# Two-layer conditioned trunk: gated convolution, differential attention, grouped mixture of experts

A Trainium2 kernel in Tile, and a series of changes to it. Each change is traced through the code, then its result is given.

The kernel runs a gated convolution layer and an expert layer, then projects keys and values, runs differential attention and a second expert layer, and normalises the result. All large weights form one list, `stream`, which `upto` loads through `nc.sync` into the `NW` slots of `wp`; `W` loads on demand, and `prepare` splits weights into high and low parts until `LA` items, counted from the current one, are ready. Activations live in `bigp`, half-width temporaries in `p2k`, and matmul results in eight PSUM banks of `acc`. Modulation products run on TensorE or, through `step` and `tick`, on VectorE between other work. Semaphores are generated from the tile accesses, and a tile takes its slot at its first write and gives it back after its last access, so the order of the code decides which tiles are live together.

## The inputs

The reference program's inputs, by name, type and shape:

~~~text
x: float32 [1, 256, 1024]
c: float32 [1, 1024]
mod_w: float32 [2, 1024, 6144]
mod_b: float32 [2, 6144]
norm_mix_g: float32 [2, 1024]
norm_ffn_g: float32 [2, 1024]
conv_in_w: float32 [1, 1024, 3072]
conv_w: float32 [1, 3, 1024]
conv_b: float32 [1, 1024]
conv_out_w: float32 [1, 1024, 1024]
kv_mod_w: float32 [1024, 2048]
kv_mod_b: float32 [2048]
kv_norm_g: float32 [1024]
kv_w: float32 [1024, 2048]
q_w: float32 [1, 1024, 1024]
lam_q1: float32 [1, 64]
lam_k1: float32 [1, 64]
lam_q2: float32 [1, 64]
lam_k2: float32 [1, 64]
subln_g: float32 [1, 128]
o_w: float32 [1, 1024, 1024]
router_group_w: float32 [2, 1024, 4]
router_group_b: float32 [2, 4]
router_exp_w: float32 [2, 1024, 16]
router_exp_b: float32 [2, 16]
exp_w1: float32 [2, 16, 1024, 512]
exp_w3: float32 [2, 16, 1024, 512]
exp_w2: float32 [2, 16, 512, 1024]
final_norm_g: float32 [1024]
~~~

## The kernel

This version passes the check below. Parts that the changes do not touch are left out, as marked.

~~~python
import math
from contextlib import ExitStack
import concourse.bass as bass
import concourse.tile as tile
from concourse import mybir
from concourse._compat import with_exitstack
from concourse.masks import make_identity
F32 = mybir.dt.float32
FR = mybir.dt.float32r
BF16 = mybir.dt.bfloat16
I32 = mybir.dt.int32
ALU = mybir.AluOpType
AF = mybir.ActivationFunctionType
AX = mybir.AxisListType
PSUM = bass.MemoryType.PSUM
D = 1024
S = 256
K = 8
NH = 8
NE = 16
CAP = 64
EPS = 1e-6
LAMBDA_INIT = 0.8 - 0.6 * math.exp(-0.3)
NW = 14
NT = 11
LA = 3
OV = 3, 6
TICK = 2
NG = 4
@with_exitstack
def tile_yoco_trunk(ctx: ExitStack, tc: tile.TileContext,
                    x, c, mod_w, mod_b, norm_mix_g, norm_ffn_g, conv_in_w, conv_w, conv_b,
                    conv_out_w, kv_mod_w, kv_mod_b, kv_norm_g, kv_w, q_w, lam_q1, lam_k1,
                    lam_q2, lam_k2, subln_g, o_w, router_group_w, router_group_b,
                    router_exp_w, router_exp_b, exp_w1, exp_w3, exp_w2, final_norm_g, out):
    nc = tc.nc
    PE, V, A, G = nc.tensor, nc.vector, nc.scalar, nc.gpsimd
    const = ctx.enter_context(tc.tile_pool(name="const", bufs=1))
    wp = ctx.enter_context(tc.tile_pool(name="wp", bufs=NW))
    bigp = ctx.enter_context(tc.tile_pool(name="bigp", bufs=5))
    rowp = ctx.enter_context(tc.tile_pool(name="rowp", bufs=2))
    p2k = ctx.enter_context(tc.tile_pool(name="p2k", bufs=NT))
    p1 = ctx.enter_context(tc.tile_pool(name="p1", bufs=1))
    sm = ctx.enter_context(tc.tile_pool(name="sm", bufs=1))
    acc = ctx.enter_context(tc.tile_pool(name="acc", bufs=8, space=PSUM))
    ctx.enter_context(tc.manual_schedule())
    def ps(name):
        return acc.tile([128, 512], F32, name=name, tag="acc")
    def hi_part(hi, a):
        A.activation(hi, a, AF.Copy)
    def lo_part(eng, lo, a, hi):
        eng.tensor_tensor(lo, a, hi.bitcast(F32), op=ALU.subtract)
    def t2k(name, dt=F32, n=512):
        return p2k.tile([128, n], dt, name=name, tag="t2k")
    def pk(w):
        return w.rearrange("(p k) f -> p k f", p=128)
    def kp(w):
        return w.rearrange("(k p) f -> p k f", p=128)
    def half(h):
        return slice(512 * h, 512 * h + 512)
    stream = []
    def add(*ks, n=2):
        for i in range(n):
            for key, src in ks:
                m = src.shape[1] // n
                stream.append((key, i * m, src[:, i * m:i * m + m]))
    def mod_chunk(l, v, h):
        add((("mod", l, v, h), pk(mod_w[l][:, half(2 * v + h)])))
    def pair(l, n, last=False):
        es = (2 * n, 2 * n + 1)
        add(*((("w1", l, e), pk(exp_w1[l, e])) for e in es))
        add(*((("w3", l, e), pk(exp_w3[l, e])) for e in es), n=4 if last else 2)
        if last:
            for h in range(2):
                add(*((("w2", l, e, h), pk(exp_w2[l, e])[:, :, half(h)]) for e in es), n=2 + 2 * h)
        else:
            add(*((("w2", l, e), pk(exp_w2[l, e])) for e in es))
    for v in range(2):
        for h in range(2):
            mod_chunk(0, v, h)
    CIN = [(blk, j) for j in range(2) for blk in "cvb"]
    for i, (blk, j) in enumerate(CIN):
        s0 = 2 * "bcv".index(blk) + j
        add((("cin", blk, j), pk(conv_in_w[0][:, half(s0)])))
        mod_chunk(0, 2 + i // 2, i % 2)
    for h in range(2):
        add((("cout", h), kp(conv_out_w[0][:, half(h)])))
        mod_chunk(0, 5, h)
    for v in range(2):
        for h in range(2):
            add((("kvm", v, h), pk(kv_mod_w[:, half(2 * v + h)])))
    for n in range(8):
        pair(0, n)
    for h in range(4):
        add((("kv", h), pk(kv_w[:, half(h)])))
        if h < 2:
            mod_chunk(1, 0, h)
            if h == 1:
                mod_chunk(1, 1, 0)
        else:
            mod_chunk(1, (1, 2)[h - 2], (1, 0)[h - 2])
    for h, vs in enumerate((((2, 1),), ((3, 0), (3, 1)))):
        add((("q", h), pk(q_w[0][:, half(h)])))
        for v in vs:
            mod_chunk(1, *v)
    add(*((("o", h), kp(o_w[0][:, half(h)])) for h in range(2)))
    mod_chunk(1, 4, 0)
    mod_chunk(1, 4, 1)
    mod_chunk(1, 5, 0)
    mod_chunk(1, 5, 1)
    for n in range(8):
        pair(1, n, n == 7)
    where, size, tiles = {}, {}, {}
    for i, (key, k0, src) in enumerate(stream):
        where[key, k0] = i
        size[key] = src.shape[1]
    nxt = [0]
    part = [None, 2048]
    def upto(n):
        while nxt[0] < min(n, len(stream)):
            key, k0, src = stream[nxt[0]]
            kn, fn = src.shape[1:]
            if kn * fn < 2048:
                if part[1] == 2048:
                    part[:] = [wp.tile([128, 2048], F32, name="w"), 0]
                w = part[0][:, part[1]:part[1] + kn * fn].rearrange("p (n f) -> p n f", n=kn)
                part[1] += kn * fn
            else:
                w = wp.tile([128, kn, fn], F32, name="w")
            nc.sync.dma_start(w, src)
            tiles[key, k0] = w
            nxt[0] += 1
    def W(key, k, n=1):
        k0 = k - k % size[key]
        upto(where[key, k0] + 1)
        w = tiles[key, k0]
        return w[:, k - k0, :] if n == 1 else w[:, k - k0:k - k0 + n, :]
    prepared, order = {}, []
    def prepare(n):
        while len(prepared) < min(n, len(order)):
            kk = order[len(prepared)]
            w = W(*kk)
            hi, lo = t2k("whi", FR), t2k("wlo", FR)
            hi_part(hi, w)
            lo_part(V if kk[1] % 4 == 1 and kk[0] not in (("q", 1), ("o", 0), ("o", 1)) else G, lo, w, hi)
            prepared[kk] = hi, lo
    def parts(key, k):
        prepare(order.index((key, k)) + LA)
        return prepared[key, k]
    class Proj:
        def __init__(self, key, xh, xl, across, name):
            self.key, self.xh, self.xl, self.across = key, xh, xl, across
            self.p = [ps(name), ps(name)]
            if across:
                for p in self.p:
                    PE.matmul(p, lhsT=zero.to_broadcast([128, 128]), rhs=zero.to_broadcast([128, 512]),
                              start=True, stop=False)
        def step(self, k, tts=(0, 1)):
            wh, wl = parts(self.key, k)
            xh, xl = self.xh(k), self.xl(k)
            for i, (w, x) in enumerate(((wh, xh), (wh, xl), (wl, xh))):
                first, last = k + i == 0, k + i == K + 1
                if self.across:
                    for b in range(4):
                        PE.matmul(self.p[b // 2][:, 256 * (b % 2):256 * (b % 2) + 256],
                                  lhsT=w[:, 128 * b:128 * b + 128], rhs=x,
                                  start=False, stop=last and b % 2 == 1)
                else:
                    for tt in tts:
                        PE.matmul(self.p[tt], lhsT=x[:, 128 * tt:128 * tt + 128], rhs=w,
                                  start=first, stop=last)
    xs = const.tile([128, 2, D], F32, name="xs")
    for tt in range(2):
        nc.sync.dma_start(xs[:, tt], x[0, 128 * tt:128 * tt + 128, :])
    R = const.tile([42, 512], F32, name="R")
# ... lines 176 to 187 left out
    ident = const.tile([128, 128], F32, name="ident")
    make_identity(nc, ident)
    neghalf = const.tile([128, 16], F32, name="neghalf")
    G.memset(neghalf, -0.5)
    sel4 = const.tile([128, 1], F32, name="sel4")
# ... lines 193 to 195 left out
    zero = const.tile([128, 1], BF16, name="zero")
    G.memset(zero, 0.0)
    ones = const.tile([128, 128], F32, name="ones")
    G.memset(ones, 1.0)
    iot = const.tile([128, 128], F32, name="iot")
    G.iota(iot, pattern=[[1, 128]], base=0, channel_multiplier=0,
           allow_small_or_imprecise_dtypes=True)
    tri = const.tile([128, 128], F32, name="tri")
    G.iota(tri, pattern=[[-1, 128]], base=0, channel_multiplier=1,
           allow_small_or_imprecise_dtypes=True)
    G.tensor_scalar(tri, tri, 0.0, 1.0, op0=ALU.is_lt, op1=ALU.mult)
    low4 = const.tile([128, 4, 4], F32, name="low4")
    G.iota(low4, pattern=[[1, 4], [-1, 4]], base=0, channel_multiplier=0,
           allow_small_or_imprecise_dtypes=True)
    G.tensor_scalar(low4, low4, 0.0, 1.0, op0=ALU.is_gt, op1=ALU.mult)
    tmp = bigp.tile([128, 2048], F32, name="tmp", tag="big")
    C33 = tmp[0:33, 0:128]
    G.dma_start(C33[0:24], conv_w[0].rearrange("w (k p) -> (w k) p", p=128))
    G.dma_start(C33[24:32], conv_b[0].rearrange("(k p) -> k p", p=128))
    G.dma_start(C33[32:33], subln_g)
    rg = tmp[:, 128:192].rearrange("p (l n) -> p l n", l=2)
    re = tmp[:, 192:448].rearrange("p (l n) -> p l n", l=2)
    G.dma_start(rg, router_group_w.rearrange("l (p k) n -> p l (k n)", p=128))
    G.dma_start(re, router_exp_w.rearrange("l (p k) n -> p l (k n)", p=128))
    rb = const.tile([128, 2, 20], F32, name="rb")
    for n0, src in ((0, router_group_b), (4, router_exp_b)):
        n = src.shape[1]
        G.dma_start(rb[:, :, n0:n0 + n], bass.AP(tensor=src.tensor, offset=src.offset,
                                                 ap=[[0, 128], [n, 2], [1, n]]))
    lamv = tmp[:, 512:768].rearrange("p (i n) -> p i n", i=4)
    for i, v in enumerate((lam_q1, lam_k1, lam_q2, lam_k2)):
        G.dma_start(lamv[:, i, :], v.to_broadcast([128, 64]))
    pcol = ps("pcol")
    for k in range(K):
        for h in range(2):
            PE.matmul(pcol[64 * h:64 * h + 64, 21 * k:21 * k + 21], lhsT=R[:, k::8],
                      rhs=ident[0:42, h:42:2], start=True, stop=True)
    Rc = const.tile([128, K, 21], F32, name="Rc")
    V.tensor_copy(Rc, pcol[:, 0:21 * K].rearrange("p (k v) -> p k v", k=K))
    cact = const.tile([128, K], F32, name="cact")
    A.activation(cact, Rc[:, :, 20], AF.Silu)
    rw = const.tile([128, 2, K, 32], F32, name="rw")
    G.memset(rw, 0.0)
    for l in range(2):
        G.tensor_copy(rw[:, l, :, 0:4], rg[:, l].rearrange("p (k n) -> p k n", k=K))
        G.tensor_copy(rw[:, l, :, 4:20], re[:, l].rearrange("p (k n) -> p k n", k=K))
    def gemv_pe(key):
        p = ps("pg")
        for i in range(2):
            for j in range(4):
                PE.matmul(p[32 * j:32 * j + 32], lhsT=cact[:, 4 * i + j:4 * i + j + 1].to_broadcast([128, 32]), rhs=W(key, 4 * i + j),
                          start=i == 0, stop=i == 1)
        g = t2k("gsb")
        A.activation(g, p, AF.Copy)
        return g, sel4
    def gemv_v(key):
        g = t2k("gsb")
        def op(k):
            if k == 0:
                V.tensor_scalar(g, W(key, 0), cact[:, 0:1], None, op0=ALU.mult)
            else:
                V.scalar_tensor_tensor(g, W(key, k), cact[:, k:k + 1], g, op0=ALU.mult, op1=ALU.add)
        def add_bias(r):
            V.scalar_tensor_tensor(g[0:42], R, ident[0:42, r:r + 1], g[0:42], op0=ALU.mult, op1=ALU.add)
        return g, ones[:, 0:1], op, add_bias
    waiting, running, ready = [], [], []
    def step(n):
        for _ in range(n):
            if not running:
                if not waiting:
                    return
                t = waiting.pop(0)
                g, o, op, add_bias = gemv_v(t.next_key())
                ops = [lambda k=k, op=op: op(k) for k in range(K)]
                if isinstance(t, Row):
                    ops.append(lambda r=t.bias(len(t.part)), f=add_bias: f(r))
                running.extend([t, (g, o), ops])
            t, part, ops = running
            ops.pop(0)()
            if not ops:
                t.part.append(part)
                ready.append([t, 0])
                running.clear()
    def finish(age=0):
        while ready and ready[0][1] >= age:
            ready.pop(0)[0].finish()
    def tick(n):
        step(n)
        for t in ready:
            t[1] += 1
        finish(3)
    class Cols:
        def __init__(self, keys):
            self.keys, self.pc = list(keys), None
            self.part = []
        def next_key(self):
            return self.keys[len(self.part)]
        def finish(self):
            if self.pc is None:
                self.pc = sm.tile([128, K], F32, name="pcs", bufs=4)
                self.h = 0
            g, s = self.part[self.h]
            p = ps("pc")
            rng = slice(64 * self.h, 64 * self.h + 64)
            for k in range(K):
                PE.matmul(p[rng, k:k + 1], lhsT=g[:, k::8], rhs=s, start=True, stop=True)
            V.tensor_copy(self.pc[rng], p[rng, 0:K])
            self.h += 1
    class Row:
        def __init__(self, l, v):
            self.l, self.v = l, v
            self.row = rowp.tile([128, D], F32, name="row")
            self.part, self.h = [], 0
        def next_key(self):
            return "mod", self.l, self.v, len(self.part)
        def bias(self, h):
            return 12 * self.l + 2 * self.v + h
        def finish(self):
            g, s = self.part[self.h]
            p = ps("pr")
            if s is sel4:
                row_bias(p, self.bias(self.h), start=True, stop=False)
            PE.matmul(p, lhsT=s.to_broadcast([128, 128]), rhs=g, start=s is not sel4, stop=True)
            A.activation(self.row[:, half(self.h)], p, AF.Copy)
            self.h += 1
    def pe_start(task):
        task.part.append(gemv_pe(task.next_key()))
    def at_once(task):
        pe_start(task)
        task.finish()
    def mod_cols(l, v):
        return Cols([("mod", l, v, h) for h in range(2)])
    def shift_scale(prefix, csh, csc, v, gidx):
        sh = const.tile([128, K], F32, name=prefix + "sh")
        V.tensor_add(sh, csh.pc, Rc[:, :, v])
        gsc = const.tile([128, K], F32, name=prefix + "gs")
        V.scalar_tensor_tensor(gsc, csc.pc, 1.0, Rc[:, :, v + 1], op0=ALU.add, op1=ALU.add)
        V.tensor_mul(gsc, gsc, Rc[:, :, gidx])
        return sh, gsc
    def row_bias(p, r, **kw):
        PE.matmul(p, lhsT=ident[0:42, r:r + 1].to_broadcast([42, 128]), rhs=R, **kw)
    class Norm:
        def __init__(self):
            self.ss = sm.tile([128, 2, 2], F32, name="ss", bufs=2)
        def square(self, tt, h):
            A.activation(t2k("sq"), xs[:, tt, half(h)], AF.Square, accum_out=self.ss[:, tt, h:h + 1])
        def rstd(self):
            ms = sm.tile([128, 2], F32, name="ms", bufs=2)
            V.tensor_add(ms, self.ss[:, :, 0], self.ss[:, :, 1])
            V.tensor_scalar(ms, ms, 1.0 / D, EPS, op0=ALU.mult, op1=ALU.add)
            rstd = sm.tile([128, 2], F32, name="rstd", bufs=2)
            G.tensor_tensor(rstd, ms, neghalf[:, 0:2], op=ALU.pow)
            return rstd
        def apply(self):
            rstd = self.rstd()
            xn = bigp.tile([128, 2, D], F32, name="xn", tag="big")
            V.tensor_scalar(xn[:, 0], xs[:, 0], rstd[:, 0:1], None, op0=ALU.mult)
            A.activation(xn[:, 1], xs[:, 1], AF.Copy, scale=rstd[:, 1:2])
            return xn
    def transposed(xn, k2):
        p = ps("ph")
        for kk in range(2):
            for tt in range(2):
                PE.transpose(p[:, 256 * kk + 128 * tt:256 * kk + 128 * tt + 128],
                             xn[:, tt, 2 * k2 + kk::8], ident)
        return p
    def pairs(p):
        return p.rearrange("p (k t) -> p k t", k=2)
    def modulate(h, mod, k, on_v, src=None):
        sh, gsc = mod
        src = h if src is None else src
        if on_v:
            V.tensor_scalar(h, src, gsc[:, k:k + 1], sh[:, k:k + 1], op0=ALU.mult, op1=ALU.add)
        else:
            A.activation(h, src, AF.Identity, scale=gsc[:, k:k + 1], bias=sh[:, k:k + 1])
    def split(xh, xl, x, eng):
        hi_part(xh, x)
        lo_part(eng, xl, x, xh)
    def route(l, hT, fill):
# ... lines 375 to 379 left out
        lq = p2k.tile([128, S], F32, name="lq", tag="t2k")
# ... lines 381 to 385 left out
        lg = sm.tile([128, 2, 20], F32, name="lg")
# ... lines 387 to 392 left out
        ahead = p1.tile(b4, F32, name="ahead", tag="ohc", bufs=4)
        tie = p1.tile(b4, F32, name="tie", tag="ohc", bufs=4)
# ... lines 395 to 398 left out
        rank = sm.tile([128, 2, 20], F32, name="rank")
        V.tensor_reduce(rank.rearrange("p t (g e) -> p (t g) e", e=4), ahead, axis=AX.X, op=ALU.add)
        ohg = sm.tile([128, 2, 4], F32, name="ohg")
        V.tensor_scalar(ohg, rank[:, :, 0:4], 1.0, None, op0=ALU.is_lt)
        sel = sm.tile([128, 3, NE], F32, name="sel")
# ... lines 404 to 413 left out
        m5 = sm.tile([128, 10, 1], F32, name="m5")
        V.tensor_reduce(m5, r4, axis=AX.X, op=ALU.max)
        ex = sm.tile([128, 2, 20], F32, name="ex")
# ... lines 417 to 421 left out
        posm = sm.tile([128, 2, NE], F32, name="posm")
# ... lines 423 to 426 left out
        def weights():
            V.scalar_tensor_tensor(ex[:, :, 4:20], rank[:, :, 4:20], 2.0, ex[:, :, 4:20],
                                   op0=ALU.is_lt, op1=ALU.mult)
            den = sm.tile([128, 2, 5], F32, name="den")
# ... lines 431 to 434 left out
            comb = sm.tile([128, 2, NE], F32, name="comb")
# ... lines 436 to 441 left out
    def most(tot):
        pp = ps("pp")
        PE.matmul(pp[:, 0:16], lhsT=ones, rhs=tot, start=True, stop=True)
        cnt = sm.tile([128, 1], F32, name="cnt")
        V.tensor_reduce(cnt, pp[:, 0:16], axis=AX.X, op=ALU.max)
        cnti = sm.tile([128, 1], I32, name="cnti")
        V.tensor_copy(cnti, cnt)
        return cnti
    class Gather:
        def __init__(self, m, xhl, posm, comb, mod):
            self.m, self.xhl, self.comb, self.mod = m, xhl, comb, mod
            self.oh = p1.tile([128, 2, 4, CAP], FR, name="ohe")
            for tt in range(2):
                V.tensor_tensor(self.oh[:, tt], iot[:, None, 0:CAP].to_broadcast([128, 4, CAP]),
                                posm[:, tt, 4 * m:4 * m + 4][:, :, None].to_broadcast([128, 4, CAP]),
                                op=ALU.is_equal)
            self.xg = bigp.tile([128, K, 4 * CAP], F32, name="xg", tag="big")
# ... lines 459 to 472 left out
        def back(self):
            oh = self.oh.bitcast(F32)
            self.st = p2k.tile([128, 2, S], FR, name="sct", tag="t2k")
            self.cs = sm.tile([128, 2], F32, name="cs", bufs=2)
            p, pc = ps("psc"), ps("pcs")
            for i in range(2):
                o = [oh[:, tt, 2 * i:2 * i + 2].rearrange("p e s -> p (e s)") for tt in range(2)]
                for tt in range(2):
                    PE.transpose(p[:, 256 * i + 128 * tt:256 * i + 128 * tt + 128], o[tt], ident)
                e = 4 * self.m + 2 * i
                for tt in range(2):
                    PE.matmul(pc[:, 2 * i:2 * i + 2], lhsT=o[tt], rhs=self.comb[0][:, tt, e:e + 2],
                              start=tt == 0, stop=tt == 1)
            A.activation(self.st, p.rearrange("p (i t) -> p i t", i=2), AF.Copy)
            for i in range(2):
                r = slice(64 * i, 64 * i + 64)
                A.activation(self.cs[r], pc[r, i:4:2], AF.Copy)
    def moe_up(l, n, xg, nm, mid=None):
        es = (2 * n, 2 * n + 1)
        p = ps("p" + nm)
        for k in range(K):
            for i in range(2):
                c = 64 * (2 * (n % 2) + i)
                PE.matmul(p[64 * i:64 * i + 64], lhsT=xg[:, k, c:c + 64],
                          rhs=W((nm, l, es[i]), k), start=k == 0, stop=k == K - 1)
            if k == 3 and mid is not None:
                mid()
        return p
    def moe_hid(pw1, pw3):
        s = t2k("silu")
        A.activation(s, pw1, AF.Silu)
        V.tensor_mul(s, s, pw3)
        return s
    def moe_hid_T(hid):
        p = ps("pht")
        for k in range(4):
            PE.transpose(p[:, 128 * k:128 * k + 128], hid[:, k::4], ident)
        hT = p2k.tile([128, 4, 128], F32, name="hidT", tag="t2k")
        A.activation(hT, p.rearrange("p (k s) -> p k s", k=4), AF.Copy)
        return hT
    def moe_down(l, n, hT, cs, row, st):
        es = (2 * n, 2 * n + 1)
        ys = []
        py = [ps("py") for _ in range(2)]
        last = l == 1 and n == 7
        for h, k in [(h, k) for h in range(2) for k in range(4)]:
            for i in range(2):
                w = W(("w2", l, es[i], h), k) if last else W(("w2", l, es[i]), k)[:, half(h)]
                PE.matmul(py[h][64 * i:64 * i + 64], lhsT=hT[:, k, 64 * i:64 * i + 64],
                          rhs=w, start=k == 0, stop=k == 3)
            if last and (h, k) == (1, 1):
                moe_scatter(ys, st, then1, (0,))
            if k == 3:
                y = t2k("y")
                V.scalar_tensor_tensor(y, py[h], cs[:, n % 2:n % 2 + 1], row[:, half(h)],
                                       op0=ALU.mult, op1=ALU.mult)
                if n == 7:
                    ys.append((y,))
                else:
                    ys.append((t2k("yh", FR), t2k("yl", FR)))
                    split(*ys[h], y, G)
        return ys, st
    def moe_scatter(ys, st, then=None, hs=(0, 1)):
        for h in hs:
            for tt in range(2):
                p = ps("psx")
                sel = st[:, 128 * tt:128 * tt + 128]
                if len(ys[h]) == 1:
                    PE.matmul(p, lhsT=sel.bitcast(F32), rhs=ys[h][0], start=True, stop=True)
                else:
                    for i, v in enumerate(ys[h]):
                        PE.matmul(p, lhsT=sel, rhs=v, start=i == 0, stop=i == 1)
                V.tensor_add(xs[:, tt, half(h)], xs[:, tt, half(h)], p)
                if then is not None:
                    then(tt, h)
    def moe_overflow(l, xhl, posm, comb, cnti, sh, gsc, row):
        v = nc.values_load(cnti[0:1, 0:1], min_val=0, max_val=S)
        with tc.If(v > CAP):
            with tc.For_i(0, NE, 1) as ei:
                pc = sm.tile([128, 2, 1], F32, name="ovp")
                cc = sm.tile([128, 2, 1], F32, name="ovc")
                V.tensor_copy(pc, posm[:, :, bass.ds(ei, 1)])
                V.tensor_copy(cc, comb[:, :, bass.ds(ei, 1)])
                pb = sm.tile([128, 2, 1], F32, name="ovb")
                oh = p1.tile([128, 2, 128], FR, name="ovo", tag="ohe")
                sc = p1.tile([128, 2, 128], F32, name="ovs", tag="ohc", bufs=4)
                xg = bigp.tile([128, K, 128], F32, name="ovx", tag="big")
                st = p2k.tile([128, S], F32, name="ovst", tag="t2k")
                wt = wp.tile([128, 2 * D], F32, name="w")
                wt2 = wp.tile([128, D], F32, name="w")
                shd = p2k.tile([128, 2, 128], F32, name="ovsl", tag="t2k")
                s, hd = shd[:, 0], shd[:, 1]
                y = t2k("ovy0"), t2k("ovy1")
                for b in range(2):
                    lo = CAP + 128 * b
                    V.tensor_scalar(pb, pc, float(-lo), None, op0=ALU.add)
# ... lines 569 to 571 left out
                    for k4 in range(2):
                        p = ps("ovg")
                        for kk in range(4):
                            for i, a in enumerate(xhl):
                                for tt in range(2):
                                    PE.matmul(p[:, 128 * kk:128 * kk + 128],
                                              lhsT=a[:, tt, 4 * k4 + kk::8], rhs=oh[:, tt],
                                              start=i + tt == 0, stop=i + tt == 2)
                        for kk in range(4):
                            k = 4 * k4 + kk
                            V.tensor_scalar(xg[:, k], p[:, 128 * kk:128 * kk + 128],
                                            gsc[:, k:k + 1], sh[:, k:k + 1],
                                            op0=ALU.mult, op1=ALU.add)
# ... lines 585 to 589 left out
                    for fb in range(4):
                        fs = slice(128 * fb, 128 * fb + 128)
                        w1 = wt[:, 0:D].rearrange("p (k f) -> p k f", k=K)
                        w3 = wt[:, D:2 * D].rearrange("p (k f) -> p k f", k=K)
                        w2 = wt2
# ... lines 595 to 612 left out
                    for h in range(2):
                        for tt in range(2):
                            p = ps("ovsx")
                            PE.matmul(p, lhsT=st[:, 128 * tt:128 * tt + 128], rhs=y[h],
                                      start=True, stop=True)
                            V.tensor_add(xs[:, tt, half(h)], xs[:, tt, half(h)], p)
    def moe(l, norm, sh, gsc, row, fill, then):
        xn = norm.apply()
        fill()
        hT = bigp.tile([128, K, S], F32, name="hT", tag="big")
        for k2 in range(K // 2):
            p = transposed(xn, k2)
            for kk in range(2):
                modulate(hT[:, 2 * k2 + kk], (sh, gsc), 2 * k2 + kk, kk == 0, p[:, 256 * kk:256 * kk + 256])
        xhl = [bigp.tile([128, 2, D], FR, name=n, tag="big") for n in ("xh", "xl")]
        for h in range(2):
            split(*(v[:, :, half(h)] for v in xhl), xn[:, :, half(h)], G)
        posm, comb, tot = route(l, hT, fill)
        comb = [comb]
        gs = {}
        def gather(n, stage):
            if n > 6:
                return
            if stage == 0:
                gs[n] = gs[n + 1] = Gather(n // 2, xhl, posm, comb, (sh, gsc))
            gs[n].part(stage)
        def rest():
            gather(0, 1)
            comb[0] = comb[0]()
        gather(0, 0)
        late = None
        for n in range(8):
            last = l == 1 and n == 7
            if last:
                upto(len(stream))
            g = gs[n]
            pw1 = moe_up(l, n, g.xg, "w1", rest if n == 0 else None)
            if n in (5, 6):
                fill()
            if last and late is not None:
                moe_scatter(*late)
            pw3 = moe_up(l, n, g.xg, "w3")
            hid = moe_hid(pw1, pw3)
            if late is not None and not last:
                moe_scatter(*late)
            if n == 0:
                fill()
                g.back()
            hT = moe_hid_T(hid)
            gather(n - n % 2 + 2, n % 2)
            late = moe_down(l, n, hT, g.cs, row, g.st[:, n % 2])
            if n % 2 and n < 7:
                gs[n + 1].back()
            if n == max(0, OV[l] - 2):
                cnti = most(tot)
            if l == 0 and n == 7:
                prepare(len(prepared) + 3)
            if n == OV[l]:
                moe_scatter(*late)
                late = None
                upto(len(stream) if l else where[("w1", l, 2 * n + 2), 0] + NW - 2)
                moe_overflow(l, xhl, posm, comb[0], cnti, sh, gsc, row)
        moe_scatter(*late, then, (1,) if l == 1 else (0, 1))
    norm = Norm()
    for tt in range(2):
        for h in range(2):
            norm.square(tt, h)
    xn = norm.apply()
    hT = bigp.tile([128, K, S], F32, name="hT", tag="big")
    for k2 in range(K // 2):
        A.activation(hT[:, 2 * k2:2 * k2 + 2], pairs(transposed(xn, k2)), AF.Copy)
    csh, csc = mod_cols(0, 0), mod_cols(0, 1)
    for t in (csh, csc):
        for _ in range(2):
            at_once(t)
    amod = shift_scale("a0", csh, csc, 0, 14)
    hTh, hTl = (bigp.tile([128, K, S], FR, name=n, tag="big") for n in ("hTh", "hTl"))
    for k in range(0, K, 2):
        for kk in (k, k + 1):
            modulate(hT[:, kk], amod, kk, kk % 3 != 2)
        split(hTh[:, k:k + 2], hTl[:, k:k + 2], hT[:, k:k + 2], V)
    lsum = const.tile([128, 2], F32, name="lsum")
    V.tensor_mul(lamv[:, 0:4:2], lamv[:, 0:4:2], lamv[:, 1:4:2])
    V.tensor_reduce(lsum, lamv[:, 0:4:2], axis=AX.X, op=ALU.add)
    pcv = ps("pcv")
    PE.transpose(pcv[:, 0:33], C33, ident[0:33, 0:33])
    cw = const.tile([128, 33], F32, name="cw")
    V.tensor_copy(cw, pcv[:, 0:33])
    rowa = Row(0, 2)
    csh, csc = mod_cols(0, 3), mod_cols(0, 4)
    waiting.extend(t for t in (rowa, csh, csc) for _ in range(2))
    yT = bigp.tile([128, K, S], F32, name="yT", tag="big")
    order.extend((("cin", *c), k) for c in CIN for k in range(K))
    order.extend((("cout", h), k) for h in range(2) for k in range(K))
    yTh, yTl = hTh, hTl
    for i, (blk, j) in enumerate(CIN):
        if blk == "c":
            czs = bigp.tile([128, 2, 4, S], F32, name="czs", tag="big")
            cs, zs = czs[:, 0], czs[:, 1]
        pr = Proj(("cin", blk, j), lambda k: hTh[:, k], lambda k: hTl[:, k], True, "pci")
        for k in range(K):
            pr.step(k)
            tick(1)
            if (blk, j) == ("b", 1) and k in (1, 3):
                split(yTh[:, k - 1:k + 1], yTl[:, k - 1:k + 1], yT[:, k - 1:k + 1], G)
        for b2 in range(2):
            pv = pr.p[b2].rearrange("p (b t) -> p b t", b=2)
# ... lines 720 to 722 left out
            elif blk == "v":
                V.tensor_mul(zs[:, bs], pv, cs[:, bs])
                for b in (2 * b2, 2 * b2 + 1):
# ... lines 726 to 729 left out
                    for d in (1, 2):
                        t = 2 - d
                        V.scalar_tensor_tensor(zc[:, d:S], zs[:, b, 0:S - d], cw[:, 8 * t + ch:8 * t + ch + 1],
                                               zc[:, d:S], op0=ALU.mult, op1=ALU.add)
            else:
                V.tensor_mul(yT[:, 4 * j + 2 * b2:4 * j + 2 * b2 + 2], pv, cs[:, bs])
    for k in (4, 6):
        split(yTh[:, k:k + 2], yTl[:, k:k + 2], yT[:, k:k + 2], V)
    def residual(p, row, norm, tt, h):
        t = t2k("t")
        V.tensor_mul(t, p, row.row[:, half(h)])
        (V if h else G).tensor_tensor(xs[:, tt, half(h)], xs[:, tt, half(h)], t, op=ALU.add)
        norm.square(tt, h)
    step(100)
    finish()
    sh, gsc = shift_scale("f0", csh, csc, 3, 16)
    rowf = Row(0, 5)
    waiting.append(rowf)
    norm = Norm()
    for h in range(2):
        pr = Proj(("cout", h), lambda k: yTh[:, k], lambda k: yTl[:, k], False, "po")
        for k in range(K):
            pr.step(k)
            tick(1)
        for tt in range(2):
            residual(pr.p[tt], rowa, norm, tt, h)
    kvsh = Cols([("kvm", 0, h) for h in range(2)])
    kvsc = Cols([("kvm", 1, h) for h in range(2)])
    kvmod = []
    fl = [lambda: (pe_start(rowf), pe_start(kvsh)), lambda: pe_start(kvsh), lambda: pe_start(kvsc),
          lambda: (rowf.finish(), kvsh.finish(), kvsh.finish(), pe_start(kvsc), kvsc.finish(),
                   kvsc.finish(), kvmod.extend(shift_scale("kv", kvsh, kvsc, 12, 18)))]
    def fill0():
        if fl:
            fl.pop(0)()
    normB = Norm()
    order.extend((("kv", j), k) for j in range(4) for k in range(K))
    order.extend((("q", j), k) for j in range(2) for k in range(K))
    order.extend((("o", h), k) for k in range(6) for h in range(2))
    order.extend((("o", h), k) for h in range(2) for k in range(6, 8))
    moe(0, norm, sh, gsc, rowf.row, fill0, normB.square)
    xn = normB.apply()
    hh, hl, qh = (bigp.tile([128, K, S], dt, name=n, tag="big") for n, dt in (("hh", FR), ("hl", FR), ("qh", F32)))
    ph = [transposed(xn, k2) for k2 in range(K // 2)]
    kvh = []
    for k2 in range(K // 2 + 1):
        if k2 < K // 2:
            kvh.append(pairs(t2k("kvh")))
            for kk in range(2):
                modulate(kvh[k2][:, kk], kvmod, 2 * k2 + kk, True, ph[k2][:, 256 * kk:256 * kk + 256])
            hi_part(hh[:, 2 * k2:2 * k2 + 2], kvh[k2])
        if k2 > 0:
            ks = slice(2 * k2 - 2, 2 * k2)
            lo_part(V, hl[:, ks], kvh[k2 - 1], hh[:, ks])
    kT = bigp.tile([128, NH, S], F32, name="kT", tag="big")
    vv = bigp.tile([128, 2, D], F32, name="vv", tag="big")
    scratch = wp.tile([128, 2048], F32, name="w")
    prb = scratch[:, 0:1536].rearrange("p (h i n) -> p h i n", h=2, i=2)
    dist, maskb = scratch[:, 1536:1792], scratch[:, 1792:2048]
    G.iota(dist, pattern=[[-1, S]], base=128, channel_multiplier=1,
           allow_small_or_imprecise_dtypes=True)
    G.tensor_scalar(maskb, dist, 0.0, -8e30, op0=ALU.is_lt, op1=ALU.mult)
    G.tensor_scalar(dist, dist, -8.0, None, op0=ALU.mult)
# ... lines 793 to 795 left out
    fsh, fsc = mod_cols(1, 3), mod_cols(1, 4)
    waiting.extend(t for t in (csh, csc, rowa, fsh, fsc)[:NG] for _ in range(2))
    for j in range(4):
        pr = Proj(("kv", j), lambda k: hh[:, k], lambda k: hl[:, k], j < 2, "pkv")
        for k in range(K):
            pr.step(k)
            tick(1 + k % 2 if j < 3 else 1)
            if j == 0 and k < K // 2:
                A.activation(qh[:, 2 * k:2 * k + 2], pairs(ph[k]), AF.Copy)
            if (j, k) == (3, 0):
                while len(csc.part) < 2:
                    step(1)
                finish()
                qmod = shift_scale("a1", csh, csc, 6, 15)
                for kk in range(K):
                    modulate(qh[:, kk], qmod, kk, kk % 3 != 2)
            if j == 3:
                if k % 2 == 1:
                    hi_part(hh[:, k - 1:k + 1], qh[:, k - 1:k + 1])
                elif k > 1:
                    lo_part(V, hl[:, k - 2:k], qh[:, k - 2:k], hh[:, k - 2:k])
        if j == 3:
            lo_part(V, hl[:, 6:8], qh[:, 6:8], hh[:, 6:8])
        for u in range(2):
            if j < 2:
                h = 4 * j + 2 * u
                A.activation(kT[:, h:h + 2], pr.p[u].rearrange("p (b t) -> p b t", b=2), AF.Copy)
            else:
                A.activation(vv[:, u, half(j - 2)], pr.p[u], AF.Copy)
    nlam = sm.tile([128, 1], F32, name="nlam")
    V.scalar_tensor_tensor(nlam, lsum[:, 1:2], -LAMBDA_INIT, lsum[:, 0:1], op0=ALU.add, op1=ALU.subtract)
    subc = sm.tile([128, 1], F32, name="subc")
    V.tensor_scalar(subc, cw[:, 32:33], 1.0 - LAMBDA_INIT, None, op0=ALU.mult)
    qT = bigp.tile([128, NH, S], F32, name="qT", tag="big")
    oT, oTh, oTl = kT, hh, hl
    cols = {1: slice(0, 256), 0: slice(256, 384)}
    scs, sts, aTs, pos, ons = {}, {}, {}, {}, {}
    def q_chunk(j):
        return Proj(("q", j), lambda k: hh[:, k], lambda k: hl[:, k], True, "pq")
    def q_done(j, pr):
        for u in range(2):
            h = 4 * j + 2 * u
            A.activation(qT[:, h:h + 2], pr.p[u].rearrange("p (b t) -> p b t", b=2), AF.Copy)
    biases = {}
    def head_bias(h):
        biases[h] = p1.tile([128, S], F32, name="bias", tag="ohc", bufs=4)
        G.tensor_scalar(biases[h], dist, 2.0 ** (-8.0 * (h + 1) / NH), None, op0=ALU.mult)
    def scores(h):
        scs[h] = ps("psc0"), ps("psc1")
        for qb in (1, 0):
            for i, p in enumerate(scs[h]):
                PE.matmul(p[:, cols[qb]], lhsT=qT[64 * i:64 * i + 64, h, 128 * qb:128 * qb + 128],
                          rhs=kT[64 * i:64 * i + 64, h, 0:128 * (qb + 1)], start=True, stop=True)
    def biased(h):
        pr = prb[:, h % 2]
        st = sts[h] = sm.tile([128, 4, 4], F32, name="sms", bufs=4)
# ... lines 852 to 857 left out
    def exps(h):
        pr, st = prb[:, h % 2], sts[h]
        for qb in (1, 0):
            for i in range(2):
                c = 2 * qb + i
                A.activation(pr[:, i, cols[qb]], pr[:, i, cols[qb]], AF.Exp, bias=st[:, 1, c:c + 1],
                             accum_out=st[:, 2, c:c + 1])
    def combine(h):
        pr, st = prb[:, h % 2], sts[h]
        V.reciprocal(st[:, 3], st[:, 2])
        V.scalar_tensor_tensor(st[:, 1, 0:2], st[:, 3, 1:4:2], nlam, st[:, 2, 0:4:2], op0=ALU.mult, op1=ALU.mult)
        for qb in (1, 0):
            V.scalar_tensor_tensor(pr[:, 0, cols[qb]], pr[:, 1, cols[qb]], st[:, 1, qb:qb + 1],
                                   pr[:, 0, cols[qb]], op0=ALU.mult, op1=ALU.add)
    def probs_T(h):
        p = ps("paT")
        for b in range(3):
            PE.transpose(p[:, 128 * b:128 * b + 128], prb[:, h % 2, 0, 128 * b:128 * b + 128], ident)
        aT = p2k.tile([128, 3, 128], F32, name="aT", tag="t2k")
        A.activation(aT, p[:, 0:384].rearrange("p (b q) -> p b q", b=3), AF.Copy)
        aTs[h] = aT
    def attend(h):
# ... lines 880 to 885 left out
        o = ons[h] = p1.tile([128, 2, 128], F32, name="on", tag="ohc", bufs=4)
# ... lines 887 to 889 left out
    def head_rstd(h):
        st = sts[h]
        V.tensor_scalar(st[:, 0, 0:2], st[:, 0, 0:2], 1.0 / 128, EPS, op0=ALU.mult, op1=ALU.add)
        G.tensor_tensor(st[:, 1, 2:4], st[:, 0, 0:2], neghalf[:, 0:2], op=ALU.pow)
        G.tensor_tensor(st[:, 0, 2:4], st[:, 1, 2:4], st[:, 3, 0:4:2], op=ALU.mult)
    def head_norm(h):
        for t in range(2):
            A.activation(ons[h][:, t], pos[h][:, 128 * t:128 * t + 128], AF.Copy,
                         scale=sts[h][:, 0, 2 + t:3 + t])
    def head_T(h):
        p = ps("pot")
        for t in range(2):
            PE.transpose(p[:, 128 * t:128 * t + 128], ons[h][:, t], ident)
        V.tensor_scalar(oT[:, h], p[:, 0:S], subc, None, op0=ALU.mult)
    def head_hi(h):
        hi_part(oTh[:, h], oT[:, h])
    def head_lo(h):
        lo_part(V, oTl[:, h], oT[:, h], oTh[:, h])
    def when(f, h):
        if 0 <= h < NH:
            f(h)
# ... lines 911 to 960 left out
    frow = rowp.tile([128, D], F32, name="row")
    def final_row(h):
        p = ps("pf")
        row_bias(p, 38 + h, start=True, stop=True)
        A.activation(frow[:, half(h)], p, AF.Copy)
    fl1 = [lambda: (pe_start(rowf), pe_start(rowf)), rowf.finish, lambda: None, rowf.finish,
           lambda: final_row(0), lambda: final_row(1)]
    def fill1():
        if fl1:
            fl1.pop(0)()
    ss = sm.tile([128, 2, 2], F32, name="ss", bufs=2)
    ms = sm.tile([128, 2], F32, name="ms", bufs=2)
    def then1(tt, h):
# ... lines 974 to 979 left out
        rstd = sm.tile([128, 2], F32, name="rstd", bufs=2)
# ... lines 981 to 985 left out
        o = bigp.tile([128, 2, D], F32, name="xo", tag="big")
# ... lines 987 to 993 left out
_INS = ['x', 'c', 'mod_w', 'mod_b', 'norm_mix_g', 'norm_ffn_g', 'conv_in_w', 'conv_w', 'conv_b',
# ... lines 995 to 997 left out
_OUTS = [((1, 256, 1024), 'float32')]
def kernel(**inputs):
# ... lines 1000 to 1006 left out
    for name in _INS:
        a = _np.ascontiguousarray(inputs[name])
        arrays[f"in_{name}_dram"] = a
        args.append(nc.dram_tensor(f"in_{name}_dram", a.shape, _mybir.dt.from_np(a.dtype),
                                   kind="ExternalInput").ap())
    for i, (shape, dtype) in enumerate(_OUTS):
        args.append(nc.dram_tensor(f"out_{i}_dram", shape, _mybir.dt.from_np(_np.dtype(dtype)),
# ... lines 1014 to 1019 left out
~~~

## The check

Each version is built for the chip and then run in the instruction-level simulator with its race detector on. The run must end, and the outputs must be finite and agree with the reference within bounds. A version can fail by a data race (a PSUM bank conflict among them), a semaphore race, a deadlock, NaN or inf, wrong values, a read of memory that it has not written, or a refusal by the build. The simulator fills memory that was never written with NaN and refuses most reads of bytes that still belong to an earlier tile. Tile gives a tile its slot at its first write; tiles of one tag take their slots in the order in which the code first writes them, while other ready work may be reordered; a deadlock over slots is found when the kernel is built.

## Change 1, to the kernel above

~~~diff
--- before.py
+++ after.py
@@ -21,7 +21,7 @@
 CAP = 64
 EPS = 1e-6
 LAMBDA_INIT = 0.8 - 0.6 * math.exp(-0.3)
-NW = 14
+NW = 15
 NT = 11
 LA = 3
 OV = 3, 6
@@ -37,7 +37,7 @@
     PE, V, A, G = nc.tensor, nc.vector, nc.scalar, nc.gpsimd
     const = ctx.enter_context(tc.tile_pool(name="const", bufs=1))
     wp = ctx.enter_context(tc.tile_pool(name="wp", bufs=NW))
-    bigp = ctx.enter_context(tc.tile_pool(name="bigp", bufs=5))
+    bigp = ctx.enter_context(tc.tile_pool(name="bigp", bufs=4))
     rowp = ctx.enter_context(tc.tile_pool(name="rowp", bufs=2))
     p2k = ctx.enter_context(tc.tile_pool(name="p2k", bufs=NT))
     p1 = ctx.enter_context(tc.tile_pool(name="p1", bufs=1))
~~~

The change raises `NW` from 14 to 15, giving `wp` one more slot, and cuts `bigp` from five buffers to four. Two things are to be checked: whether every "big" tile, `vv` in the key/value projections included, finds one of four slots released by its first write, and whether the `upto` before `moe_overflow`, which scales with `NW`, leaves slots for `wt` and `wt2`.

After layer 0, `xn` is read out by the four `transposed` calls and frees its slot. `hh` and `hl` are first written in the `k2` loop, `qh` during the `j = 0` projection and `kT` after it: four tiles in four slots. At `j = 2`, `A.activation(vv[:, u, half(j - 2)], pr.p[u], AF.Copy)` asks for a fifth. `hh` and `hl` are still read by the `j = 3` projection, `kT` by `scores`, and `qh` by `modulate` and `hi_part` under `j == 3`.

The `hi_part` reads of `qh` run on `A` and are written behind the `vv` copy. The Trainium skill, page "TensorE: Matmul & The Clock Gate", states that the ScalarE queue is strict FIFO. The kernel's `tc.manual_schedule()` keeps the instructions on `A` in the written order, so the `vv` copy waits for a slot, `qh` keeps its slot at least until `hi_part` has read it, and `hi_part` waits behind the `vv` copy.

The `upto` place holds: layer 0 loads `NW - 2` = 13 tiles, plus `wt` and `wt2` makes 15; layer 1 needs 12 + 2 = 14. A spare `wp` slot cannot serve tag "big", so the build stops at `vv`.

Verdict: it deadlocks.

Result: the version deadlocked.

~~~text
DeadlockException: Deadlock detected!
Tile vv_3359 (needed by I-3831, InstActivation from kernel.py::824) is waiting for a slot of tag 'big' of pool 'bigp' (bufs=4); all of that tag's slots are held by hh_3315, hl_3316, kT_3358, qh_3317.
Tile w_4404 (needed by I-4405, InstDMACopy from kernel.py::130) is waiting for a slot of tag 'w' (without tag= or offset=, a tile's tag is its name) of pool 'wp' (bufs=15); all of that tag's slots are held by w_3360, w_3791, w_3793, w_3845, w_3920, w_3922, w_3924, w_4002, w_4073, w_4092, w_4094, w_4160, w_4271, w_4366, w_4368.
If the tiles on a line above must be live at the same time, raise bufs= for their tag or give some of them another tag.
  line 1015, in kernel: with _tile.TileContext(nc) as tc:
~~~

## Change 2, to the kernel above

~~~diff
--- before.py
+++ after.py
@@ -21,7 +21,7 @@
 CAP = 64
 EPS = 1e-6
 LAMBDA_INIT = 0.8 - 0.6 * math.exp(-0.3)
-NW = 14
+NW = 15
 NT = 11
 LA = 3
 OV = 3, 6
@@ -37,7 +37,7 @@
     PE, V, A, G = nc.tensor, nc.vector, nc.scalar, nc.gpsimd
     const = ctx.enter_context(tc.tile_pool(name="const", bufs=1))
     wp = ctx.enter_context(tc.tile_pool(name="wp", bufs=NW))
-    bigp = ctx.enter_context(tc.tile_pool(name="bigp", bufs=5))
+    bigp = ctx.enter_context(tc.tile_pool(name="bigp", bufs=4))
     rowp = ctx.enter_context(tc.tile_pool(name="rowp", bufs=2))
     p2k = ctx.enter_context(tc.tile_pool(name="p2k", bufs=NT))
     p1 = ctx.enter_context(tc.tile_pool(name="p1", bufs=1))
@@ -208,7 +208,7 @@
     G.iota(low4, pattern=[[1, 4], [-1, 4]], base=0, channel_multiplier=0,
            allow_small_or_imprecise_dtypes=True)
     G.tensor_scalar(low4, low4, 0.0, 1.0, op0=ALU.is_gt, op1=ALU.mult)
-    tmp = bigp.tile([128, 2048], F32, name="tmp", tag="big")
+    tmp = wp.tile([128, 2048], F32, name="w")
     C33 = tmp[0:33, 0:128]
     G.dma_start(C33[0:24], conv_w[0].rearrange("w (k p) -> (w k) p", p=128))
     G.dma_start(C33[24:32], conv_b[0].rearrange("(k p) -> k p", p=128))
@@ -234,11 +234,6 @@
     V.tensor_copy(Rc, pcol[:, 0:21 * K].rearrange("p (k v) -> p k v", k=K))
     cact = const.tile([128, K], F32, name="cact")
     A.activation(cact, Rc[:, :, 20], AF.Silu)
-    rw = const.tile([128, 2, K, 32], F32, name="rw")
-    G.memset(rw, 0.0)
-    for l in range(2):
-        G.tensor_copy(rw[:, l, :, 0:4], rg[:, l].rearrange("p (k n) -> p k n", k=K))
-        G.tensor_copy(rw[:, l, :, 4:20], re[:, l].rearrange("p (k n) -> p k n", k=K))
     def gemv_pe(key):
         p = ps("pg")
         for i in range(2):
@@ -670,7 +665,7 @@
             if n == OV[l]:
                 moe_scatter(*late)
                 late = None
-                upto(len(stream) if l else where[("w1", l, 2 * n + 2), 0] + NW - 2)
+                upto(len(stream) if l else where[("w1", l, 2 * n + 2), 0] + NW - 3)
                 moe_overflow(l, xhl, posm, comb[0], cnti, sh, gsc, row)
         moe_scatter(*late, then, (1,) if l == 1 else (0, 1))
     norm = Norm()
@@ -685,12 +680,23 @@
     for t in (csh, csc):
         for _ in range(2):
             at_once(t)
+    order.extend((("cin", *c), k) for c in CIN for k in range(K))
+    order.extend((("cout", h), k) for h in range(2) for k in range(K))
+    prepare(2)
     amod = shift_scale("a0", csh, csc, 0, 14)
     hTh, hTl = (bigp.tile([128, K, S], FR, name=n, tag="big") for n in ("hTh", "hTl"))
-    for k in range(0, K, 2):
-        for kk in (k, k + 1):
-            modulate(hT[:, kk], amod, kk, kk % 3 != 2)
-        split(hTh[:, k:k + 2], hTl[:, k:k + 2], hT[:, k:k + 2], V)
+    for k in range(0, K + 2, 2):
+        if k < K:
+            for kk in (k, k + 1):
+                modulate(hT[:, kk], amod, kk, True)
+            hi_part(hTh[:, k:k + 2], hT[:, k:k + 2])
+        if k > 0:
+            lo_part(V, hTl[:, k - 2:k], hT[:, k - 2:k], hTh[:, k - 2:k])
+    rw = const.tile([128, 2, K, 32], F32, name="rw")
+    G.memset(rw, 0.0)
+    for l in range(2):
+        G.tensor_copy(rw[:, l, :, 0:4], rg[:, l].rearrange("p (k n) -> p k n", k=K))
+        G.tensor_copy(rw[:, l, :, 4:20], re[:, l].rearrange("p (k n) -> p k n", k=K))
     lsum = const.tile([128, 2], F32, name="lsum")
     V.tensor_mul(lamv[:, 0:4:2], lamv[:, 0:4:2], lamv[:, 1:4:2])
     V.tensor_reduce(lsum, lamv[:, 0:4:2], axis=AX.X, op=ALU.add)
@@ -702,8 +708,6 @@
     csh, csc = mod_cols(0, 3), mod_cols(0, 4)
     waiting.extend(t for t in (rowa, csh, csc) for _ in range(2))
     yT = bigp.tile([128, K, S], F32, name="yT", tag="big")
-    order.extend((("cin", *c), k) for c in CIN for k in range(K))
-    order.extend((("cout", h), k) for h in range(2) for k in range(K))
     yTh, yTl = hTh, hTl
     for i, (blk, j) in enumerate(CIN):
         if blk == "c":
@@ -769,7 +773,8 @@
     order.extend((("o", h), k) for h in range(2) for k in range(6, 8))
     moe(0, norm, sh, gsc, rowf.row, fill0, normB.square)
     xn = normB.apply()
-    hh, hl, qh = (bigp.tile([128, K, S], dt, name=n, tag="big") for n, dt in (("hh", FR), ("hl", FR), ("qh", F32)))
+    hh, hl = (bigp.tile([128, K, S], FR, name=n, tag="big") for n in ("hh", "hl"))
+    qh = wp.tile([128, K, S], F32, name="w")
     ph = [transposed(xn, k2) for k2 in range(K // 2)]
     kvh = []
     for k2 in range(K // 2 + 1):
@@ -826,7 +831,7 @@
     V.scalar_tensor_tensor(nlam, lsum[:, 1:2], -LAMBDA_INIT, lsum[:, 0:1], op0=ALU.add, op1=ALU.subtract)
     subc = sm.tile([128, 1], F32, name="subc")
     V.tensor_scalar(subc, cw[:, 32:33], 1.0 - LAMBDA_INIT, None, op0=ALU.mult)
-    qT = bigp.tile([128, NH, S], F32, name="qT", tag="big")
+    qT = wp.tile([128, NH, S], F32, name="w")
     oT, oTh, oTl = kT, hh, hl
     cols = {1: slice(0, 256), 0: slice(256, 384)}
     scs, sts, aTs, pos, ons = {}, {}, {}, {}, {}
~~~

The change shrinks `bigp` to four buffers, raises `NW` to 15, moves `tmp`, `qh` and `qT` into `wp`, and reorders the first modulation and weight preparation. Two things are to be checked: whether at most four "big" tiles are live at every first write, and whether `wp` still has slots for streamed weights while `tmp`, `qh`, `scratch` and `qT` are held.

In the first layer `xn` is read out before `hTh`, leaving `hT`, `hTh`, `hTl`. The convolution holds `hTh`, `hTl`, `yT` and one `czs`, whose last reader is the "b" block of its own `j`. In `moe`, `xn`, `hT`, `xh`, `xl` are four; `split` ends `xn`, and `hT` goes only to `route`, whose last part, `weights`, is called by `rest`, so `xh`, `xl` and two `xg` follow. At the overflow one `xg` is spent and `ovx` takes its place. Attention holds `hh`, `hl`, `kT`, `vv`. The count never reaches five.

When `prepare(2)` runs, `wp` has received `tmp`, eight modulation tiles and one "cin" tile, ten in 15 slots, and `tmp` is read out soon after.

The last reader of `qh`, `lo_part(V, hl[:, 6:8], qh[:, 6:8], hh[:, 6:8])`, precedes the first write of `qT` in `q_done`. Beside `scratch` only one of them is live, leaving 15 - 2 = 13 slots for the stream; the passing kernel serves the same `W` calls there with 14 - 1 = 13. Each overflow needs 12 + 2 = 14 slots.

Verdict: it passes the check.

Result: the version passed the check.

## Change 3, on top of change 2

~~~diff
--- before.py
+++ after.py
@@ -551,7 +551,7 @@
                 pb = sm.tile([128, 2, 1], F32, name="ovb")
                 oh = p1.tile([128, 2, 128], FR, name="ovo", tag="ohe")
                 sc = p1.tile([128, 2, 128], F32, name="ovs", tag="ohc", bufs=4)
-                xg = bigp.tile([128, K, 128], F32, name="ovx", tag="big")
+                xg = wp.tile([128, K, 128], F32, name="w")
                 st = p2k.tile([128, S], F32, name="ovst", tag="t2k")
                 wt = wp.tile([128, 2 * D], F32, name="w")
                 wt2 = wp.tile([128, D], F32, name="w")
@@ -665,7 +665,7 @@
             if n == OV[l]:
                 moe_scatter(*late)
                 late = None
-                upto(len(stream) if l else where[("w1", l, 2 * n + 2), 0] + NW - 3)
+                upto(len(stream) if l else where[("w1", l, 2 * n + 2), 0] + NW - 2)
                 moe_overflow(l, xhl, posm, comb[0], cnti, sh, gsc, row)
         moe_scatter(*late, then, (1,) if l == 1 else (0, 1))
     norm = Norm()
~~~

The change allocates the overflow path's `xg` from `wp` instead of `bigp` and lets layer 0 prefetch to `NW - 2` rather than `NW - 3` ahead of it. Two things are to be checked: whether layer 0's prefetched weights together with `xg`, `wt` and `wt2` fit in `wp`'s 15 slots, and whether layer 1's remaining stream fits there beside the same three tiles.

At layer 0 the overflow follows `n = 3`, when all of pair 3's weights have been read by `moe_up` and `moe_down`. `upto` then runs to `where[("w1", l, 2 * n + 2), 0] + NW - 2`, which with `NW = 15` is 13 tiles: the twelve of pair 4 and the first `w1` tile of pair 5. None of these has a reader before `moe_overflow`. The body now takes three tiles of name "w": `xg`, `wt` and `wt2`. That makes 13 + 3 = 16 against 15 slots, with only two free.

The `tc.If` block is scheduled as one unit, so no outside instruction can give up a slot halfway through it. It waits for a third slot. That slot can come only from a `moe_up` or `moe_down` read at `n = 4` or `5`, and those are written behind the block. Neither side can move.

Layer 1 alone would fit: after `n = 6` the stream has pair 7 left, twelve tiles, and 12 + 3 = 15. The build meets layer 0's block first and deadlocks there.

Verdict: it deadlocks.

Result: the version deadlocked.

~~~text
DeadlockException: Deadlock detected!
Tile w_2471 (needed by I-2451, BassTileConditionalBlock from kernel.py::545) is waiting for a slot of tag 'w' (without tag= or offset=, a tile's tag is its name) of pool 'wp' (bufs=15); only 13 of that tag's slots are held (by w_2411, w_2413, w_2415, w_2417, w_2419, w_2421, w_2423, w_2425, w_2427, w_2429, w_2431, w_2433, w_2435), but this control-flow block can't start until as many are free as its body uses.
If the tiles on a line above must be live at the same time, raise bufs= for their tag or give some of them another tag.
  line 1020, in kernel: with _tile.TileContext(nc) as tc:
~~~

## Change 4, on top of change 2

~~~diff
--- before.py
+++ after.py
@@ -551,7 +551,7 @@
                 pb = sm.tile([128, 2, 1], F32, name="ovb")
                 oh = p1.tile([128, 2, 128], FR, name="ovo", tag="ohe")
                 sc = p1.tile([128, 2, 128], F32, name="ovs", tag="ohc", bufs=4)
-                xg = bigp.tile([128, K, 128], F32, name="ovx", tag="big")
+                xg = wp.tile([128, K, 128], F32, name="w")
                 st = p2k.tile([128, S], F32, name="ovst", tag="t2k")
                 wt = wp.tile([128, 2 * D], F32, name="w")
                 wt2 = wp.tile([128, D], F32, name="w")
~~~

The change allocates the overflow path's `xg` from `wp` instead of `bigp`, leaving the prefetch distances unchanged. Two things are to be checked: whether in layer 1 the tiles loaded by `upto(len(stream))` fit in `wp` beside `xg`, `wt` and `wt2`, and whether in layer 0 the prefetch up to `NW - 3` leaves three slots for those tiles.

At layer 1 `upto(len(stream))` runs after `n = 6`, with pair 6 fully read. Pair 7 has four full `w1` tiles. Its eight `w3` pieces are half tiles and pack into four; its `w2` pieces are four halves in two tiles and eight quarters in two more. That is twelve. `scratch` and `qT` serve only the attention functions, which are done. With `xg`, `wt` and `wt2` the sum is 12 + 3 = 15, equal to `NW`, so the `tc.If` block finds its three slots.

At layer 0 `where[("w1", l, 2 * n + 2), 0] + NW - 3` ends twelve tiles past the start of pair 4, exactly its four `w1`, four `w3` and four `w2` tiles. Pair 3 has been read, the `kvm` chunks were read by the entries of `fl`, and `tmp` ended before `moe`. `scratch`, `qh` and `qT` are first written later. Again 12 + 3 = 15.

The new `xg` has 8 x 128 = 1024 floats per partition and fits a slot of 2048, while `bigp` has one tile fewer to hold.

Verdict: it passes the check.

Result: the version passed the check.

## Change 5, on top of change 4

~~~diff
--- before.py
+++ after.py
@@ -21,7 +21,7 @@
 CAP = 64
 EPS = 1e-6
 LAMBDA_INIT = 0.8 - 0.6 * math.exp(-0.3)
-NW = 15
+NW = 14
 NT = 11
 LA = 3
 OV = 3, 6
~~~

The change lowers `NW` from 15 to 14, which takes one slot from `wp` and shortens layer 0's prefetch by one tile. Two things are to be checked: whether `wp` can hold the streamed weights of the attention phase beside `scratch`, `qh` and `qT`, and whether the tiles of `upto(len(stream))` in layer 1 fit in 14 slots beside the overflow's `xg`, `wt` and `wt2`.

The last reader of `qh`, `lo_part(V, hl[:, 6:8], qh[:, 6:8], hh[:, 6:8])`, precedes `qT`'s first write in `q_done`, so `scratch` and one of the two take two slots and twelve remain. `csh` and `csc` are consumed at `(j, k) == (3, 0)`. When the first "o" tile loads, `prepare` has already read both "q" chunks; unread are at most the eight tiles of `mod_chunk(1, 2, 0)` to `mod_chunk(1, 3, 1)` and four "o" tiles, twelve. The projections fit.

Layer 0's overflow fits too: `NW - 3` = 11 tiles and three for `xg`, `wt`, `wt2` make 14.

Layer 1's `upto` bound does not use `NW`. After `n = 6`, `upto(len(stream))` loads all of pair 7: four `w1` tiles, four packed `w3` tiles and four packed `w2` tiles. Twelve of 14 slots are held and two are free, while the body of `tc.If(v > CAP)` uses three. The twelve are read by `moe_up` and `moe_down` at `n = 7`, behind the block; the block waits for a third slot, and its release waits for the block. The build ends in deadlock.

Verdict: it deadlocks.

Result: the version deadlocked.

~~~text
DeadlockException: Deadlock detected!
Tile w_6169 (needed by I-6149, BassTileConditionalBlock from kernel.py::545) is waiting for a slot of tag 'w' (without tag= or offset=, a tile's tag is its name) of pool 'wp' (bufs=14); only 12 of that tag's slots are held (by w_6099, w_6101, w_6103, w_6105, w_6107, w_6110, w_6113, w_6116, w_6119, w_6122, w_6125, w_6130), but this control-flow block can't start until as many are free as its body uses.
If the tiles on a line above must be live at the same time, raise bufs= for their tag or give some of them another tag.
  line 1020, in kernel: with _tile.TileContext(nc) as tc:
~~~
